# Hybrid state-space and gated spatial mixing layer for prompt and sample

A Trainium2 kernel in Tile, and a series of changes to it. Each change is traced through the code, then its result is given.

The kernel walks the prompt in blocks of 512 rows and joins the short sample stream to one of them. Rows and weights are split into float16 high and low parts, and TensorE forms three partial products per pair; blocks below `FROM` use plain products, and later blocks use seven products over sums of half blocks, whose weight sums are built during block 1 and kept in `w_dram` and `v_dram`. Each super step emits projections, while the convolution, decay, state and gating stages are queued by `later` and emitted a fixed number of ticks on. Working tiles come from the tagged slots of `wk` and the eight PSUM slots of `psp`, handed out per tag in code order. Data dependences between engines and DMAs are tracked from the tiles and guarded by generated semaphores.

## The inputs

The reference program's inputs, by name, type and shape:

~~~text
x_prompt: float32 [1, 4096, 1024]
x_sample: float32 [1, 32, 1024]
state_conv: float32 [1, 1, 3, 1536]
state_ssm: float32 [1, 1, 16, 64, 128]
c_prompt: float32 [1, 1024]
c_sample: float32 [1, 1024]
w_ada: float32 [1, 1024, 3072]
b_ada: float32 [1, 3072]
g_pre: float32 [1, 1024]
g_post: float32 [1, 1024]
w_in: float32 [1, 1024, 5648]
conv_w: float32 [1, 4, 1536]
conv_b: float32 [1, 1536]
dt_bias: float32 [1, 16]
a_log: float32 [1, 16]
d_skip: float32 [1, 16]
g_v: float32 [1, 1024]
beta_v: float32 [1, 1024]
w_s: float32 [1, 8, 128, 128]
b_s: float32 [1, 8, 128]
w_out: float32 [1, 2048, 1024]
~~~

## The kernel

This version passes the check below. Parts that the changes do not touch are left out, as marked.

~~~python
import itertools
import math
from contextlib import ExitStack
import concourse.bass as bass
import concourse.tile as tile
from concourse import mybir
from concourse._compat import with_exitstack
from concourse.masks import make_identity
F32 = mybir.dt.float32
F16 = mybir.dt.float16
BF16 = mybir.dt.bfloat16
I32 = mybir.dt.int32
AF = mybir.ActivationFunctionType
ALU = mybir.AluOpType
AX = mybir.AxisListType
P = 128
DM = 1024
KT = DM // P
HD = 64
NH = 16
EPS = 1e-6
B23 = float(2 ** 23)
V_SC = 1024.0
RSQRT_MAGIC = float(0x5F3759DF)
OFF_Z, OFF_X, OFF_B, OFF_C, OFF_DT = 0, 1024, 2048, 2304, 2560
OFF_U, OFF_V, OFF_G = 2576, 3600, 4624
R_SH, R_SC, R_GP, R_CW, R_CB, R_BV, R_GV, R_D = 0, 8, 16, 24, 72, 84, 92, 100
B11, T1, B21, B22, T2, T3, N4 = range(7)
STEPS = [("A", True, B11), ("B", True, T1), ("A", False, T2), ("C", True, B21), ("A", False, T3),
         ("B", False, B22), ("A", False, N4)]
STEPS_V = [("A", True, B11, 0), ("C", True, B21, 3), ("A", False, T2, 2), ("B", True, T1, 1), ("A", False, T3, 4),
           ("B", False, B22, 5), ("A", False, N4, 6)]
HALF = {"A": ("A", 0), "B": ("B", 0), "C": ("B", 1)}
LEAVES = [(0, 0, False), (1, 1, False), (0, 1, False), (0, 0, True), (1, 1, True), (0, 1, True), (1, 0, False)]
PARTS = ((0, 0), (0, 1), (1, 0))
FROM = 2
PLAIN = {7: (1, 0), 6: (1, 1), 0: (0, 0), 3: (0, 1)}
SUMS = (1, 4, 2, 5)
# ... lines 39 to 41 left out
    def __init__(self, name, idx, x, y, T, Q):
        self.name, self.idx, self.x, self.y, self.T, self.Q = name, idx, x, y, T, Q
        self.nch = T // Q
        self.end, self.mixes = False, []
@with_exitstack
def hybrid_step_kernel(ctx: ExitStack, tc: tile.TileContext, io: dict, out: list):
# ... lines 48 to 54 left out
    SEQ = x_p.shape[0]
    T = 512
    NB = SEQ // T
    SB = min(3, NB - 1)
    TS = x_s.shape[0]
    prompt = Stream("p", 0, x_p, y_p[0], T, P)
    sample = Stream("s", 1, x_s, y_s[0], TS, TS)
    const = ctx.enter_context(tc.tile_pool(name="const", bufs=1))
    wk = ctx.enter_context(tc.tile_pool(name="wk", bufs=1))
    psp = ctx.enter_context(tc.tile_pool(name="psp", bufs=8, space=bass.MemoryType.PSUM))
    dram = ctx.enter_context(tc.tile_pool(name="dram", bufs=1, space=bass.MemoryType.DRAM))
    def psum(name="ps"):
        return psp.tile([P, 512], F32, tag="ps", name=name)
    def big(name):
        return wk.tile([P, DM], F32, tag="big", name=name, bufs=6)
    def wslot(shape, dt, name):
        return wk.tile(shape, dt, tag="w", name=name, bufs=4)
    def region(b, name):
        return wk.tile([P, 7, 2, 4, 256], F16, tag=f"R{b % 2}", name=name, bufs=1)
    def tmp2(st, name):
        return wk.tile([P, st.T], F32, tag="t2" + st.name, name=name, bufs=5 if st is prompt else 2)
    def small(shape, name, dt=F32, bufs=2):
        return wk.tile(shape, dt, tag="sm_" + name, name=name, bufs=bufs)
    pend = []
    clk = [0, 0]
    def later(lag, fn, *args):
        if lag == 0:
            fn(*args)
            return
        clk[1] += 1
        pend.append((clk[0] + lag, clk[1], fn, args))
# ... lines 86 to 93 left out
    def drain():
        while pend:
            tick()
    def newton(dst, t, yi, a):
# ... lines 98 to 100 left out
        for it in range(3):
# ... lines 102 to 104 left out
            nc.vector.tensor_mul(dst if it == 2 else y, y, a)
    def pow2_of_ssq(ss, shape, tag, s_out, inv_out=None):
        h = small(shape, tag + "_h", I32, bufs=1)
        nc.vector.tensor_scalar_max(h.bitcast(F32), ss, 2.0 ** -60)
        nc.vector.tensor_single_scalar(h, h, 24, op=ALU.logical_shift_right)
        nc.vector.tensor_scalar(s_out.bitcast(I32), h, -B23, 203.0 * B23, op0=ALU.mult, op1=ALU.add)
        if inv_out is not None:
            nc.vector.tensor_scalar(inv_out.bitcast(I32), h, B23, 51.0 * B23, op0=ALU.mult, op1=ALU.add)
    ident = const.tile([P, P], F32, name="ident")
# ... lines 114 to 120 left out
    sc_c = const.tile([P, KT, 2], F32, name="sc_c")
    nc.scalar.activation(sc_c.rearrange("p k s -> p s k"), ps[:, 0:16].rearrange("p (s k) -> p s k", s=2), AF.Silu)
    ones = const.tile([P, P], F32, name="ones")
    nc.vector.memset(ones, 1.0)
    onesb = const.tile([P, P], BF16, name="onesb")
    nc.vector.memset(onesb, 1.0)
    tri = const.tile([P, P], F32, name="tri")
    nc.gpsimd.affine_select(tri, ones, pattern=[[1, P]], compare_op=ALU.is_ge, fill=0.0,
                            base=0, channel_multiplier=-1)
    def load_x(st, r0, n, name, t=None):
        t = big(name) if t is None else t
        nc.sync.dma_start(out=t[0:n], in_=st.x[r0:r0 + n, :])
        return t
    def phase_a(st, t0, u, lag_sq, lag, then, places=None):
        cs = (u, u + 2) if st is prompt else (0,)
        ssq = small([P, len(cs)], "ssq" + st.name)
# ... lines 137 to 140 left out
    def phase_a_squares(st, xt, ssq):
        for c, x in enumerate(xt):
            junk = tmp2(prompt, "junk").bitcast(BF16)
            nc.scalar.activation(junk[0:st.Q], x[0:st.Q], AF.Square, accum_out=ssq[0:st.Q, c:c + 1])
# ... lines 145 to 158 left out
    def new_rows(st, b):
        if st is prompt:
            st.hN, st.plN = region(b, "hTp"), b < FROM
        else:
            st.hN = wk.tile([P, 3, 2, 4, st.T], F16, tag="zsp", name="hTs", bufs=6)
    def phase_a_kt(st, xt, u, q):
        later(1, phase_a_split, st, phase_a_transpose(st, xt, q), u, q)
# ... lines 166 to 174 left out
    def phase_a_split(st, ps, u, q, alt=False):
# ... lines 176 to 200 left out
        for i, (src, slots, cs) in enumerate(parts):
            split(hN[:, slots, 0, q, cs], hN[:, slots, 1, q, cs], src, nc.vector if alt else nc.gpsimd)
    def split(hi, lo, src, eng):
        nc.scalar.activation(hi, src, AF.Copy)
        eng.tensor_tensor(lo, src, hi, op=ALU.subtract)
    a_sc = const.tile([P, 1], F32, name="a_sc")
    a_inv = const.tile([P, 1], F32, name="a_inv")
    SUPER = ([(("b", 0), ("b", 1)), (("p", 0), ("p", 1))] + [(("p", k + 2), ("g", k)) for k in range(6)] +
             [(("g", 6), ("g", 7))])
    NSS = len(SUPER)
    OFFS = {"b": (OFF_B, OFF_C), "p": (OFF_X, OFF_Z), "g": (OFF_G, OFF_U)}
    scw = const.tile([P, 4 * NSS], F32, name="scw")
    sw = const.tile([P, 4 * NSS], F32, name="sw")
    w_dram = [[dram.tile([P, 2048], F16, name=f"wd{k}_{s}", tag=f"wd{k}_{s}") for s in range(8)] for k in range(NSS)]
    v_dram = [dram.tile([P, 2048], F16, name=f"vd{j}", tag=f"vd{j}") for j in range(16)]
    o_dram = [dram.tile([P, 2048], F16, name=f"od{j}", tag=f"od{j}") for j in range(16)]
    w_in_v = w_in.rearrange("(kt p) n -> p kt n", p=P)
    def ssq_total(ss):
        n = ss.shape[-1]
        t = small([P, n], "ssb%d" % n, BF16)
        nc.vector.tensor_copy(t, ss)
        ps = psum("ps_ssq")
        nc.tensor.matmul(ps[:, 0:n], onesb, t, start=True, stop=True)
        return ps[:, 0:n]
    def split_w(dst_hi, dst_lo, wf, s):
        nc.vector.tensor_scalar(dst_hi, wf, s, None, op0=ALU.mult)
        nc.vector.scalar_tensor_tensor(dst_lo, wf, s, dst_hi, op0=ALU.mult, op1=ALU.subtract)
# ... lines 228 to 245 left out
    def spare(rows):
        return rows[:, 4:7].rearrange("p i a k t -> p (i a k t)").bitcast(F32)
# ... lines 248 to 255 left out
    def stage_scale(k):
        w = stage[k]
        s, inv = sw[:, 4 * k:4 * k + 4], scw[:, 4 * k:4 * k + 4]
        if w.split:
            nc.vector.tensor_tensor(w.ss[:, 0, 3:4], w.ss[:, 0, 3:4], w.ss[:, 1, 3:4], op=ALU.add)
        pow2_of_ssq(ssq_total(w.ss[:, 0]), [P, 4], "wp4", s, inv)
        if a_known:
            nc.vector.tensor_scalar(inv, inv, a_inv, None, op0=ALU.mult)
        else:
            early.append(inv)
    def wtile(k, s, first):
        wt = wslot([P, 2, 2, 512], F16, "wt")
        if not first:
            mark.append(nc.sync.dma_start(out=wt.rearrange("p i a c -> p (i a c)"), in_=w_dram[k][s]))
            return wt
        j, kh = PLAIN[s]
        for pi in range(2):
            n = 2 * pi + j
            scaled_split(wt[:, pi, 0], wt[:, pi, 1], stage[k].f[n][kh], sw[:, 4 * k + n:4 * k + n + 1], pi)
        nc.gpsimd.dma_start(out=w_dram[k][s], in_=wt.rearrange("p i a c -> p (i a c)"))
        return wt
    def scaled_split(hi, lo, wf, s, way):
        if way == 0:
            split_w(hi, lo, wf, s)
        else:
            nc.vector.tensor_scalar(wf, wf, s, None, op0=ALU.mult)
            split(hi, lo, wf, nc.gpsimd)
    jobs = ([("w", 0, 0), ("w", 0, 1)] + [("v", 0, q) for q in range(4)] +
            [("w", k, pi) for k in range(1, NSS) for pi in range(2)])
    def shifted(n, fn, *args):
        p = tc.cur_priority
        tc.cur_priority = p + n
        fn(*args)
        tc.cur_priority -= n
    def behind(fn, *args):
        shifted(200, fn, *args)
    mark = []
    def sums_load(f, kind, k, i):
        w = Work()
        w.a, w.b, w.t, w.o = f[:, 0:1024], f[:, 1024:2048], f[:, 2048:2560], f[:, 2560:3072]
        for j, dst in enumerate((w.a, w.b)):
            with tc.issue_after(mark[-1].ins):
                if kind == "v":
                    src = w_in.rearrange("(h k p) n -> k p h n", p=P, h=2)[i, :, :, OFF_V + j * 512:OFF_V + j * 512 + 512]
                    nc.sync.dma_start(out=dst.rearrange("p (h c) -> p h c", h=2), in_=src)
                else:
                    t, n = SUPER[k][i]
                    off = OFFS[t][j] + n * P
                    nc.sync.dma_start(out=dst.rearrange("p (k c) -> p k c", c=P), in_=w_in_v[:, :, off:off + P])
        if kind == "v":
            w.s = [vscale[half].s for half in range(2)]
            w.dst = {s: v_dram[2 * s + i // 2][:, i % 2 * 1024:(i % 2 + 1) * 1024] for s in SUMS}
        else:
            w.s = [sw[:, 4 * k + 2 * i + j:4 * k + 2 * i + j + 1] for j in range(2)]
            w.dst = {s: w_dram[k][s][:, i * 1024:(i + 1) * 1024] for s in SUMS}
        later(4, behind, sums_scale, w)
    def sums_scale(w):
        nc.scalar.activation(w.a, w.a, AF.Identity, scale=w.s[0])
        nc.vector.tensor_scalar(w.b, w.b, w.s[1], None, op0=ALU.mult)
        later(1, behind, sums_first, w)
    def sums_first(w):
        a11, a21, a22 = w.a[:, 0:512], w.b[:, 0:512], w.b[:, 512:1024]
        nc.vector.tensor_tensor(w.t, a21, a22, op=ALU.add)
        nc.vector.tensor_tensor(a21, a11, a21, op=ALU.subtract)
        later(1, behind, sums_split, w, 1, w.t, w.o)
        later(2, behind, sums_split, w, 4, a21, a22)
        later(4, behind, sums_second, w, a11, a21)
    def sums_second(w, a11, a21):
        nc.vector.tensor_tensor(w.t, w.t, a11, op=ALU.subtract)
        later(1, behind, sums_split, w, 2, w.t, a21)
        later(3, behind, sums_third, w)
    def sums_third(w):
        nc.vector.tensor_tensor(w.t, w.a[:, 512:1024], w.t, op=ALU.subtract)
        later(1, behind, sums_split, w, 5, w.t, w.o)
    def sums_split(w, s, src, out):
        o = out.bitcast(F16)
        split(o[:, 0:512], o[:, 512:1024], src, nc.vector if s in (2, 5) else nc.gpsimd)
        nc.gpsimd.dma_start(out=w.dst[s], in_=o)
    class Scale:
        def __init__(self, src, n, name):
            self.src, self.n, self.name, self.known = src, n, name, False
            self.ss = const.tile([P, n], F32, name=name + "_ss")
            self.s = const.tile([P, 1], F32, name=name + "_s")
            self.inv = const.tile([P, 1], F32, name=name + "_i")
        def load(self, i):
            wf = new_mix(prompt)
            nc.sync.dma_start(out=wf, in_=self.src[i // 2 * P:(i // 2 + 1) * P, i % 2 * 512:i % 2 * 512 + 512])
            self.squares(i, wf)
        def squares(self, i, wf):
            nc.scalar.activation(tmp2(prompt, "junk").bitcast(BF16)[:, 0:wf.shape[-1]], wf, AF.Square,
                                 accum_out=self.ss[:, i:i + 1])
# ... lines 347 to 356 left out
    sc_v = const.tile([P, 2], F32, name="sc_v")
# ... lines 358 to 382 left out
        def parts(wt):
            i = (half * 8 + k2) % 3
            wf = spare(prompt.h)[:, i * DM:(i + 1) * DM].rearrange("p (k c) -> p k c", k=2)
            mark.append(nc.sync.dma_start(out=wf, in_=w_out_v[:, 2 * k2:2 * k2 + 2, half * 512:half * 512 + 512]))
            return [(wt[:, :, 0], wt[:, :, 1], wf)]
# ... lines 388 to 390 left out
        def out(first, n):
            for k in range(n):
                order.append((o_tile, (k // 8, k % 8, first)))
# ... lines 394 to 402 left out
    def wfetch(n):
        while order and len(ready) < n:
            fn, args = order.pop(0)
            ready.append(fn(*args))
    def wget():
        wfetch(4)
        return ready.pop(0)
# ... lines 410 to 415 left out
    def load_wa(part, kt):
        wa = wslot([P, DM], F32, "wa")
        nc.sync.dma_start(out=wa, in_=w_ada[kt * P:(kt + 1) * P, part * DM:(part + 1) * DM])
        return wa[:, 0:512], wa[:, 512:1024]
    def load_halves(src, name):
        t = [wk.tile([P, 512], F32, tag="mixp", name=name, bufs=16) for _ in range(2)]
        for half in range(2):
            nc.sync.dma_start(out=t[half], in_=src[:, half * 512:(half + 1) * 512])
        return t
# ... lines 425 to 448 left out
    dtb = const.tile([P, NH], F32, name="dtb")
    gld(out=dtb, in_=io["dt_bias"].to_broadcast([P, NH]))
    a_bc = const.tile([P, NH], F32, name="a_bc")
# ... lines 452 to 454 left out
    wdt = const.tile([P, KT, 2 * NH], F16, name="wdt")
    sc_dt = const.tile([P, 1], F32, name="sc_dt")
# ... lines 457 to 469 left out
    cols = const.tile([P, P], F32, name="cols")
    mrow = [wslot([P, DM], F32, "mrow"), big("mrow")]
    for part in range(2):
# ... lines 473 to 479 left out
        if part == 0:
            tick()
            stage_load(0)
            tick()
            for kt in range(5, KT):
                wa_t[1, kt] = load_halves(w_ada[kt * P:(kt + 1) * P, DM:2 * DM], "wa")
            stage_squares(0)
    vw = []
    for half in range(2):
        vw.append([wk.tile([P, 512], F32, tag="mixp", name="vw", bufs=16) for _ in range(KT)])
        for k in range(KT):
            nc.sync.dma_start(out=vw[half][k], in_=w_in_v[:, k, OFF_V + half * 512:OFF_V + half * 512 + 512])
    stage_load(1)
    ps_x0 = [phase_a_transpose(prompt, x0[0], q) for q in range(4)]
    stage_scale(0)
    gcol = const.tile([P, 2, KT], F32, name="gcol")
    scol = const.tile([P, 2, KT], F32, name="scol")
    ps = psum("ps_modT")
    for part in range(2):
        for ct in range(KT):
            c0 = part * 2 * KT + ct * 2
            nc.tensor.transpose(ps[:, c0:c0 + 2], mrow[part][0:2, ct * P:(ct + 1) * P], ident[0:2, 0:2])
    for part, dst, row in ((0, scol, R_SH), (1, gcol, R_SC)):
        nc.vector.tensor_tensor(dst, ps[:, part * 2 * KT:(part + 1) * 2 * KT].rearrange("p (c s) -> p s c", s=2),
                                cols[:, row:row + KT].unsqueeze(1).to_broadcast([P, 2, KT]), op=ALU.add)
    nc.vector.scalar_tensor_tensor(gcol, gcol, 1.0,
                                   cols[:, R_GP:R_GP + KT].unsqueeze(1).to_broadcast([P, 2, KT]),
                                   op0=ALU.add, op1=ALU.mult)
    sq2 = const.tile([P, 2], F32, name="sq2")
    sqj = const.tile([P, 2, 2 * KT], F32, name="sqj")
    for i, (t, f) in enumerate(((gcol, math.sqrt(2 * DM)), (scol, math.sqrt(2.0)))):
        nc.scalar.activation(sqj[:, i], t.rearrange("p s k -> p (s k)"), AF.Square, scale=f, accum_out=sq2[:, i:i + 1])
    nc.vector.tensor_tensor(sq2[:, 0:1], sq2[:, 0:1], sq2[:, 1:2], op=ALU.add)
    pow2_of_ssq(ssq_total(sq2[:, 0:1]), [P, 1], "wp", a_sc, a_inv)
    nc.vector.tensor_scalar(gcol, gcol, a_sc, None, op0=ALU.mult)
    nc.vector.tensor_scalar(scol, scol, a_sc, None, op0=ALU.mult)
    for inv in early:
        nc.vector.tensor_scalar(inv, inv, a_inv, None, op0=ALU.mult)
    a_known.append(True)
    for u in range(2):
        for q in range(4):
            phase_a_split(prompt, phase_a_transpose(prompt, x0[u], q) if u else ps_x0[q], u, q, q % 2 == 1)
            if u == 0 and q == 2:
                wfetch(1)
    sp = {}
    def sp_load(g):
        sp[g] = small([P, 2 * P], "sp")
        nc.sync.dma_start(out=sp[g], in_=sp_dram[:, g, :])
    def begin(st, kind, i):
        w, Ts = Work(), st.T
        w.kind, w.i = kind, i
        nzs = 6
        if kind == "g":
            if st is prompt:
                sp_load(i)
            w.d = [wk.tile([P, Ts], F32, tag="zs" + st.name, name="us", bufs=nzs) for _ in range(1 if st is prompt else 2)]
# ... lines 536 to 538 left out
        w.xp = ([wk.tile([P, Ts + 3], F32, tag="L" + st.name, name="xp", bufs=4) for _ in range(2)] if kind == "b" else
                [wk.tile([P, Ts + 3], F32, tag="L" + st.name, name="xp", bufs=4)] if i == 1 else
                [wk.tile([P, Ts + 3], F32, tag="xp" + st.name, name="xp", bufs=1)])
# ... lines 542 to 545 left out
        if kind == "p":
            w.d.append(wk.tile([P, Ts], F32, tag="zs" + st.name, name="zs", bufs=nzs))
        return w
    def done(st, w, j):
        d = 1 if st is prompt else 0
        if w.kind == "b":
            plain = st is prompt and st.pl
            later(d * (2 + 2 * w.i + 3 * (j and not plain)), c_stage if j else b_stage, st, w.i, w, j != plain)
        elif w.kind == "p":
            if j:
                later(2 * d, silu, w.d[1])
            else:
                later(d, shifted, -150, pair_x, st, w.i, w)
        else:
            last = j if st is sample or not st.pl else 1 - j
            if j == 0:
                later(d, silu, w.d[0])
            if last:
                later(d * (2 + (1 - j)), group_u, st, w.i, w)
    def leave(s, ps, dst, scale):
        j, t, adds = LEAVES[s]
        d, sc = dst(j, t), scale(j)
        if adds:
            nc.vector.scalar_tensor_tensor(d, ps, sc, d, op0=ALU.mult, op1=ALU.add)
        else:
            nc.scalar.activation(d, ps, AF.Identity, scale=sc)
    FEW = {0: (0, 0), 1: (1, 0), 3: (0, 1), 6: (1, 2)}
    def plain_step(k):
        ws = None
        for j in (1, 0):
            ps = [psum("ps_proj") for _ in range(2)]
            for kh in range(2):
                wt = wget()
                if ws is None:
                    ws = [begin(prompt, *SUPER[k][pi]) for pi in range(2)]
                for pi in range(2):
                    n = 0
                    for q in range(4):
                        for a, b in PARTS:
                            nc.tensor.matmul(ps[pi].rearrange("p (h t) -> p h t", h=2), wt[:, pi, a, q * P:(q + 1) * P],
                                             prompt.h[:, 2 * kh:2 * kh + 2, b, q, :],
                                             start=(kh == 0 and n == 0), stop=(kh == 1 and n == 11))
                            n += 1
                        if q == 1:
# ... lines 590 to 595 left out
    def super_step(k, active):
        ws = {(st, pi): begin(st, *SUPER[k][pi]) for st in active for pi in range(2)}
        acc = {}
        if sample in active:
            ps_f = psum("ps_few")
            pv = ps_f[:, 0:8 * TS].rearrange("p (c a t) -> p c a t", c=4, a=2)
        for s, (name, starts, slot) in enumerate(STEPS):
            wt = wget()
            for pi in range(2):
                bank, h = HALF[name]
                if starts and h == 0:
                    acc[pi, bank] = psum("ps_proj")
                ps = acc[pi, bank][:, h * 256:(h + 1) * 256]
                n = 0
                for q in range(4):
                    for a, b in PARTS:
                        nc.tensor.matmul(ps, wt[:, pi, a, q * P:(q + 1) * P], prompt.h[:, slot, b, q, :],
                                         start=(starts and h == 0 and n == 0), stop=(n == 11), skip_group_check=True)
                        n += 1
                w, c = ws[prompt, pi], 4 * k + 2 * pi
                leave(s, ps, lambda j, t: w.d[j][:, t * 256:(t + 1) * 256], lambda j: scw[:, c + j:c + j + 1])
                if sample in active and s in FEW:
                    j, op = FEW[s]
                    for q in range(4):
                        nc.tensor.matmul(pv[:, 2 * pi + j], wt[:, pi, 0, q * P:(q + 1) * P], sample.h[:, op, :, q, :],
                                         start=(s == 0 and pi == 0 and q == 0), stop=False)
                        nc.tensor.matmul(pv[:, 2 * pi + j, 0], wt[:, pi, 1, q * P:(q + 1) * P], sample.h[:, op, 0, q, :],
                                         start=False, stop=(s == 6 and pi == 1 and q == 3))
                if s >= 5:
                    done(prompt, w, s - 5)
                tick()
        if sample in active:
            for pi in range(2):
                w = ws[sample, pi]
                for j in range(2):
                    i = 2 * pi + j
                    sc = scw[:, 4 * k + i:4 * k + i + 1]
                    nc.scalar.activation(w.d[j], pv[:, i, 1], AF.Identity, scale=sc)
                    nc.vector.scalar_tensor_tensor(w.d[j], pv[:, i, 0], sc, w.d[j], op0=ALU.mult, op1=ALU.add)
                for j in range(2):
                    done(sample, w, j)
    def silu(t):
        nc.scalar.activation(t, t, AF.Silu)
    def conv(st, xp, ct, dst):
        Ts = st.T
        nc.scalar.activation(st.halo[:, :, ct], xp[:, Ts:Ts + 3], AF.Copy)
        def w(k):
            return cols[:, R_CW + k * 12 + ct:R_CW + k * 12 + ct + 1]
        nc.vector.tensor_scalar(dst, xp[:, 0:Ts], w(0), cols[:, R_CB + ct:R_CB + ct + 1],
                                op0=ALU.mult, op1=ALU.add)
        for k in range(1, 4):
            nc.vector.scalar_tensor_tensor(dst, xp[:, k:k + Ts], w(k), dst, op0=ALU.mult, op1=ALU.add)
        later(2 if st is prompt else 0, silu, dst)
# ... lines 649 to 660 left out
    def dt_stage(st):
# ... lines 662 to 664 left out
        for c in range(n):
            ops = dt_rows_of(st, c)
            for i, (rows_of, kt) in enumerate(ops):
                nc.tensor.matmul(ps[0:Q, c * 32:c * 32 + 32], rows_of(0), wdt[:, kt, :], start=(i == 0), stop=False)
                nc.tensor.matmul(ps[0:Q, c * 32:c * 32 + NH], rows_of(1), wdt[:, kt, 0:NH],
                                 start=False, stop=(i == len(ops) - 1))
        pv = ps[0:Q, 0:n * 32].rearrange("q (c h) -> q c h", h=32)
        def t3(name, dt=F32, bufs=1):
            return small([P, n, NH], name + nm, dt, bufs)[0:Q]
        tmp = tmp2(prompt, "dtt")[0:Q, 0:5 * n * NH].rearrange("q (i c h) -> q i c h", i=5, h=NH)
        t, z, z2, p, e = [tmp[:, i] for i in range(5)]
        nc.vector.tensor_scalar(t, pv[:, :, 0:NH], sc_dt[0:Q], None, op0=ALU.mult)
        nc.vector.scalar_tensor_tensor(t, pv[:, :, NH:32], sc_dt[0:Q], t, op0=ALU.mult, op1=ALU.add)
        nc.vector.tensor_tensor(t, t, dtb[0:Q].unsqueeze(1).to_broadcast([Q, n, NH]), op=ALU.add)
        nc.vector.scalar_tensor_tensor(e, t, -1.0, t, op0=ALU.mult, op1=ALU.min)
        nc.scalar.activation(e, e, AF.Exp)
        nc.vector.tensor_scalar(z, e, 2.0, None, op0=ALU.add)
        nc.vector.reciprocal(z, z)
        nc.vector.tensor_mul(z, z, e)
        nc.vector.tensor_mul(z2, z, z)
        nc.vector.tensor_scalar(p, z2, 1.0 / 17, None, op0=ALU.mult)
        for k in (15, 13, 11, 9, 7, 5, 3):
            nc.vector.scalar_tensor_tensor(p, p, 1.0 / k, z2, op0=ALU.add, op1=ALU.mult)
        nc.vector.scalar_tensor_tensor(p, p, 1.0, z, op0=ALU.add, op1=ALU.mult)
        nc.vector.tensor_scalar_max(t, t, 0.0)
        st.dt = t3("dt")
        nc.vector.scalar_tensor_tensor(st.dt, p, 2.0, t, op0=ALU.mult, op1=ALU.add)
        nc.vector.tensor_tensor(e, st.dt, a_bc[0:Q].unsqueeze(1).to_broadcast([Q, n, NH]), op=ALU.mult)
        later(24, dt_cumsum, st, e)
    def dt_cumsum(st, e):
        Q, n, nm = st.Q, st.nch, st.name
        def t3(name, dt=F32, bufs=1):
            return small([P, n, NH], name + nm, dt, bufs)[0:Q]
        ps = psum("ps_ac")
        ev = e.rearrange("q c h -> q (c h)")
        nc.tensor.matmul(ps[0:Q, 0:n * NH], tri[0:Q, 0:Q], ev, start=True, stop=True)
        nc.tensor.matmul(ps[:, 256:256 + n * NH], ones[0:Q, :], ev, start=True, stop=True)
        st.ac = t3("ac")
        nc.vector.tensor_copy(st.ac.rearrange("q c h -> q (c h)"), ps[0:Q, 0:n * NH])
        st.dc = small([P, n, NH], "dc" + nm, bufs=1)
        nc.scalar.activation(st.dc.rearrange("q c h -> q (c h)"), ps[:, 256:256 + n * NH], AF.Exp)
        st.de = t3("de")
        nc.vector.tensor_tensor(st.de, ps[0:Q, 256:256 + n * NH].rearrange("q (c h) -> q c h", h=NH),
                                st.ac, op=ALU.subtract)
        nc.scalar.activation(st.de, st.de, AF.Exp)
        nc.vector.tensor_tensor(st.de, st.de, st.dt, op=ALU.mult)
        st.dd = st.de
        later(9, dt_rows, st)
    def dt_rows(st):
        Q, n, nm = st.Q, st.nch, st.name
        ps = psum("ps_a3")
        for c in range(n):
            nc.tensor.transpose(ps[0:NH, c * Q:(c + 1) * Q], st.ac[:, c, :], ident[0:Q, 0:Q])
        acT = tmp2(st, "acT")[0:NH]
        nc.vector.tensor_copy(acT, ps[0:NH, 0:st.T])
        st.acd = dram.tile([NH, st.T], F32, tag="acd" + nm, name="acd" + nm, bufs=2)
        nc.gpsimd.dma_start(out=st.acd, in_=acT)
    def b_stage(st, g, w, last):
        bT = wk.tile([P, st.T], F32, tag="zs" + st.name, name="bT", bufs=6)
        bc_conv(st, g, w, last, 0, bT)
    def c_stage(st, g, w, last):
        cT = wk.tile([P, st.T], F32, tag="cT" + st.name, name="cT", bufs=2)
        bc_conv(st, g, w, last, 1, cT)
    def bc_conv(st, g, w, last, j, dst):
        if g == 0 and not last:
            st.cT, st.cb, st.bt, st.bT = {}, [], [], {}
        conv(st, w.xp[j], 8 + 2 * j + g, dst)
# ... lines 732 to 734 left out
    def bc_stage(st, g):
        Q, n, Ts, nm = st.Q, st.nch, st.T, st.name
        bT, cT = st.bT[g], st.cT[g]
        ps = psum("ps_bt")
        for c in range(n):
            nc.tensor.transpose(ps[0:Q, c * P:(c + 1) * P], bT[:, c * Q:(c + 1) * Q], ident)
        bt = wk.tile([P, n, P], F32, tag="bt" + nm, name="bt", bufs=2)
        nc.scalar.activation(bt[0:Q].rearrange("q c m -> q (c m)"), ps[0:Q, 0:n * P], AF.Copy)
# ... lines 743 to 747 left out
        cb = wk.tile([P, n, Q], F32, tag="cb" + nm, name="cb", bufs=2)
# ... lines 749 to 751 left out
    NCH = T // P
# ... lines 753 to 776 left out
    def v_plain():
        for j in (1, 0):
# ... lines 779 to 781 left out
                def rows_of(kk, a, c):
                    return prompt.h[:, k2 // 2 * 2 + c // 2, a, k2 % 2 * 2 + kk, c % 2 * P:(c % 2 + 1) * P]
                by_rows(ps, rows_of, wt, k2 == 0, k2 == 3)
            for c in range(NCH):
# ... lines 786 to 788 left out
                else:
                    nc.scalar.activation(v, ps[c], AF.Identity, scale=sc)
    def v_stage(active, plain):
        for st in active:
            st.v = [big("v") for _ in range(st.nch)]
# ... lines 794 to 802 left out
    def v_products(active):
# ... lines 804 to 830 left out
        if sample in active:
            for j in range(2):
                ps = psum("ps_v")
                by_token(ps, ps_t[:, 4 * j * TS:4 * (j + 1) * TS], ps_t[:, (8 + 4 * j) * TS:(12 + 4 * j) * TS])
                nc.scalar.activation(sample.v[0][0:TS, j * 512:j * 512 + 512], ps[0:TS], AF.Identity,
                                     scale=sc_v[0:TS, j:j + 1])
    def v_moments(st, c, mv):
        Q = st.Q
        bn = small([P, 2, 6], "bn" + st.name)
        for half in range(2):
            nc.vector.bn_stats(bn[0:Q, half, :], st.v[c][0:Q, half * 512:half * 512 + 512])
        nc.vector.bn_aggr(mv[0:Q, c, :], bn[0:Q])
    def v_norm(st, mv):
        Q, n = st.Q, st.nch
        t = small([P, n], "nt" + st.name)[0:Q]
        r = small([P, n], "nr" + st.name)[0:Q]
        yi = small([P, n], "ny" + st.name, I32)[0:Q]
        a = small([P, n], "na" + st.name)[0:Q]
        nc.vector.tensor_scalar(t, mv[0:Q, :, 1], EPS, None, op0=ALU.add)
        newton(r, t, yi, a)
        if st is sample:
            st.vn = wslot([P, DM], F32, "vn")
            nc.vector.tensor_scalar(st.vn[0:Q], st.v[0][0:Q], mv[0:Q, 0, 0:1], r[:, 0:1],
                                    op0=ALU.subtract, op1=ALU.mult)
            v_output()
        nc.vector.tensor_scalar(r, r, V_SC, None, op0=ALU.mult)
        st.vsplit = []
        for c in range(n):
            sp = st.v[c].bitcast(F16).rearrange("p (h a d) -> p h a d", h=2, a=2)
            st.vsplit.append(sp)
            for half in range(2):
                later((4 if st is prompt else 1) * (c + 4 * half), v_split_half, st, c, half, sp, mv, r)
        if st is sample:
            st.mx = []
            for g in range(KT):
                later(4 + 2 * g, sample_spatial, g)
    def v_split_half(st, c, half, sp, mv, r):
        Q = st.Q
        t = tmp2(prompt, "vt")[0:Q]
        nc.vector.tensor_scalar(t, st.v[c][0:Q, half * 512:half * 512 + 512], mv[0:Q, c, 0:1],
                                r[:, c:c + 1], op0=ALU.subtract, op1=ALU.mult)
        later(2, split, sp[0:Q, half, 0], sp[0:Q, half, 1], t, nc.gpsimd)
    def new_mix(st):
        if st is prompt:
            return wk.tile([P, st.T], F32, tag="mixp", name="mix", bufs=16)
        if not st.mixes:
            t = wk.tile([P, 16, st.T], F32, tag="zsp", name="mixs", bufs=6)
            st.mixes = [t[:, i] for i in range(16)]
        return st.mixes.pop()
    def add_mix(st, k, m):
        last = len(st.mix) == 15
        if not st.mix:
            st.acc = wk.tile([P, st.T], F32, tag="acc" + st.name, name="acc", bufs=1)
            nc.scalar.activation(st.acc, m, AF.Square)
        else:
            sq = tmp2(st, "sq")
            nc.scalar.activation(sq, m, AF.Square)
            if last:
                st.accb = tmp2(st, "accb").bitcast(BF16)[:, 0:st.T]
            eng = nc.vector if last and st.end else nc.gpsimd
            eng.tensor_tensor(st.accb if last else st.acc, st.acc, sq, op=ALU.add)
        st.mix[k] = m
    def pair_x(st, j, w):
        w.xsT = wk.tile([P, st.T], F32, tag="xsT" + st.name, name="xsT", bufs=3)
        conv(st, w.xp[0], j, w.xsT)
        plain = st is prompt and st.pl
        lag = 8 * (j == 1) + 4 * plain
        later(lag, pair_rows, st, j, w)
        later(lag + 4, pair_decay, st, j, w)
        later(lag + 5, pair_xt, st, j, w)
    def pair_rows(st, j, w):
        w.L = []
        w.E = tmp2(st, "E")
        if st is sample:
            w.so = sample_state_in(j)
        for hh in range(2):
            row = st.acd[2 * j + hh:2 * j + hh + 1, :]
            L = wk.tile([P, st.nch, st.Q], F32, tag="L" + st.name, name="L", bufs=4)
            nc.sync.dma_start(out=L.rearrange("p c l -> p (c l)"), in_=row.to_broadcast([P, st.T]))
            nc.sync.dma_start(out=w.E[hh * HD:(hh + 1) * HD], in_=row.to_broadcast([HD, st.T]))
            w.L.append(L)
    def pair_decay(st, j, w):
        Q = st.Q
        for hh in range(2):
            L = w.L[hh] = w.L[hh][0:Q]
            for c in range(st.nch):
                nc.scalar.activation(L[:, c, :], L[:, c, :], AF.Relu, scale=-1.0, bias=st.ac[:, c, 2 * j + hh:2 * j + hh + 1])
        later(1, pair_exp, st, j, w)
    def pair_exp(st, j, w):
        for hh in range(2):
            nc.scalar.activation(w.L[hh], w.L[hh], AF.Exp, scale=-1.0)
        nc.scalar.activation(w.E, w.E, AF.Exp)
        for hh in range(2):
            later(2 + hh, pair_mask, st, j, w, hh)
    def pair_mask(st, j, w, hh):
        nc.gpsimd.tensor_tensor(w.L[hh], w.L[hh], st.cb[j // 4][0:st.Q], op=ALU.mult)
    def pair_xt(st, j, w):
        Q, n = st.Q, st.nch
        ps = psum("ps_xt")
        for c in range(n):
            nc.tensor.transpose(ps[0:Q, c * P:(c + 1) * P], w.xsT[:, c * Q:(c + 1) * Q], ident)
        later(1, shifted, -150, pair_xdt, st, j, w, ps)
        later(5, pair_state, st, j, w)
    def pair_xdt(st, j, w, ps):
        Q, n, nm = st.Q, st.nch, st.name
        w.xdt, w.xde = [wk.tile([P, n, P], F32, tag=t + nm, name=t, bufs=1)[0:Q] for t in ("xdt", "xde")]
        src = ps[0:Q, 0:n * P].rearrange("q (c m) -> q c m", c=n)
        pair_times(st, j, nc.vector, w.xde, src, st.dd)
        pair_times(st, j, nc.vector, w.xdt, src, st.dt)
    def pair_times(st, j, eng, dst, src, f):
        eng.tensor_tensor(dst.rearrange("q c (h p) -> q c h p", h=2), src.rearrange("q c (h p) -> q c h p", h=2),
                          f[:, :, 2 * j:2 * j + 2].unsqueeze(3).to_broadcast([st.Q, st.nch, 2, HD]), op=ALU.mult)
    def pair_state(st, j, w):
        n, nm = st.nch, st.name
        ps_s = psum("ps_s")
        for c in range(n):
            nc.tensor.matmul(ps_s[:, c * P:(c + 1) * P], st.bt[j // 4][0:st.Q, c, :], w.xde[:, c, :],
                             start=True, stop=True)
        w.hc = wk.tile([P, n, P], F32, tag="hc" + nm, name="hc", bufs=1)
        if st is sample:
            w.H = tmp2(prompt, "Hs")[:, 0:P]
            ps = psum("ps_h")
            nc.tensor.transpose(ps[:, 0:P], w.so, ident)
            nc.vector.tensor_copy(w.hc[:, 0, :], ps[:, 0:P])
            later(3, sample_state_out, j, w.H)
# ... lines 956 to 960 left out
    def pair_carry(st, j, w, ps_s):
        n = st.nch
        for c in range(n):
            nh = w.hc[:, c + 1, :] if c < n - 1 else w.H
# ... lines 965 to 988 left out
    def pair_gate(st, j, w):
        nc.gpsimd.tensor_tensor(w.m, w.m, w.E, op=ALU.add)
        nc.gpsimd.tensor_tensor(w.m, w.m, w.d[1], op=ALU.mult)
        later(3, add_mix, st, j, w.m)
# ... lines 993 to 1003 left out
    def group_mixed(st, g, m, mx):
        (nc.vector if st.end and g == 7 else nc.gpsimd).tensor_tensor(m, m, mx, op=ALU.mult)
        later(3, add_mix, st, 8 + g, m)
# ... lines 1007 to 1023 left out
    def sample_spatial(g):
        sp_load(g)
        sample.mx.append(new_mix(sample))
        spatial(sample, g, sample.mx[g])
# ... lines 1028 to 1056 left out
    def out_rows_last(st, c, ps):
        Q = st.Q
# ... lines 1059 to 1068 left out
    def residual(st, c, o, sl):
        rs = slice(st.t0o + c * st.Q, st.t0o + (c + 1) * st.Q)
        nc.gpsimd.dma_start(out=o, in_=st.x[rs, sl], accum_op=ALU.add)
        nc.sync.dma_start(out=st.y[rs, sl], in_=o)
    def residual_rows(st):
        st.xr = {}
        tags = [("L", T + 3, 4)] * 4 + [("xsT", T, 3)] * 3 + [("xdt", T, 1)]
        for i, (tag, n, bufs) in enumerate(tags):
            c, half = divmod(i, 2)
            t = wk.tile([P, n], F32, tag=tag + "p", name="xr", bufs=bufs)[:, 0:512]
            nc.sync.dma_start(out=t, in_=st.x[st.t0o + c * P:st.t0o + (c + 1) * P, half * 512:half * 512 + 512])
            st.xr[c, half] = t
    def out_rows(st, c, r):
        Q = st.Q
# ... lines 1083 to 1092 left out
    def gate_row(st):
        gp = []
        for half, tag in enumerate(("xde", "hc")):
            g = wk.tile([P, T], F32, tag=tag + "p", name="gp", bufs=1) if st is prompt else tmp2(prompt, "gp")
# ... lines 1097 to 1190 left out
    prompt.H = const.tile([P, DM], F32, name="Hp")
    nc.gpsimd.memset(prompt.H, 0.0)
    prompt.halo = const.tile([P, 3, 12], F32, name="halo_p")
    nc.gpsimd.memset(prompt.halo, 0.0)
    gp_dram = dram.tile([2, DM], F32, name="gp_dram")
    sp_dram = dram.tile([P, KT, 2 * P], F32, name="sp_dram")
    gvc = const.tile([P, KT], F32, name="gvc")
    pg = []
    def gate_load(k):
        wa = spare(prompt.h)[:, k % 3 * DM:(k % 3 + 1) * DM]
        nc.sync.dma_start(out=wa, in_=w_ada[k * P:(k + 1) * P, 2 * DM:3 * DM])
        later(7, gate_step, k, wa)
# ... lines 1203 to 1215 left out
    def gate_sum(gr, ba, gpo):
        nc.vector.tensor_tensor(gr[0:2], gr[0:2], ba[0:2], op=ALU.add)
        nc.vector.tensor_mul(gr[0:2], gr[0:2], gpo[0:2])
        nc.gpsimd.dma_start(out=gp_dram, in_=gr[0:2])
    ws, bs, r_sp = [], [], []
    def spatial_load():
        ws[:], bs[:] = [[wk.tile([P, 4, P], F32, tag="Lp", name=nm, bufs=4) for _ in range(2)] for nm in ("ws", "bs")]
# ... lines 1223 to 1226 left out
    def spatial_products():
        r_sp.extend(wk.tile([P, 4, P], F32, tag=tag, name="r_sp", bufs=1) for tag in ("xdep", "hcp"))
# ... lines 1229 to 1251 left out
    def start_sample(lag):
        st = sample
        def then(xt):
            new_rows(st, 0)
            for q in range(4):
                later(2 * q if lag else 0, phase_a_kt, st, xt, 0, q)
        phase_a(st, 0, 0, lag - 4 if lag else 0, lag, then)
        st.halo = const.tile([P, 3, 12], F32, name="halo_s")
# ... lines 1260 to 1262 left out
    def sample_halo(st, hr):
        ps = psum("ps_h")
        nc.tensor.transpose(ps[:, 0:36], hr, ident[0:36, 0:36])
        nc.vector.tensor_copy(st.halo.rearrange("p k c -> p (k c)"), ps[:, 0:36])
    def sample_state_in(j):
        so = tmp2(prompt, "so")[:, 0:P]
        nc.sync.dma_start(out=so, in_=io["state_ssm"][0, 0, 2 * j:2 * j + 2].rearrange("h p n -> (h p) n"))
        return so
# ... lines 1271 to 1285 left out
    if SB == 0:
        start_sample(0)
    def start_rows(b, u, lag):
        def then(xt):
            if u == 0:
# ... lines 1291 to 1296 left out
        def then(u, xt):
            for q in range(4):
                later(2 + 2 * q, phase_a_kt, prompt, xt, u, q)
# ... lines 1300 to 1302 left out
    for b in range(NB):
        first = b == 0
        active = [prompt]
        prompt.end = b == NB - 1
        prompt.h, prompt.pl = prompt.hN, prompt.plN
        if b == SB:
            sample.h = sample.hN
            active.append(sample)
        if first:
            for half in range(2):
                for k in range(KT):
                    later(k // 4 + 2 * (1 - half), vscale[half].squares, k, vw[half][k])
            later(2, stage_load, 2)
# ... lines 1316 to 1319 left out
        if first:
            dt_stage(prompt)
        outs = out_proj(prev, b == 1) if prev is not None else iter(())
        for st in prev or ():
            later(10 if b == FROM else 9, finalize_mix, st)
        if b > 1 and b + 1 < NB:
            later(2, start_rows, b + 1, 0, 6)
            later(32, start_rows, b + 1, 1, 4)
        def one_step(k):
            if prompt.pl:
                plain_step(k)
            else:
                super_step(k, active)
        if b == 1:
            f = region(0, "sums").rearrange("p i a k t -> p (i a k t)").bitcast(F32)
            places = [(40 + 16 * n, f[:, 0:3072]) for n in range(10)]
            places += [(48 + 16 * n, f[:, 3072:6144]) for n in range(9)]
            places += [(114 + 30 * n, spare(prompt.h)) for n in range(3)]
            places.sort(key=lambda p: p[0])
            for (lag, f), job in zip(places, jobs):
                later(lag, sums_load, f, *job)
        one_step(0)
        if not first:
# ... lines 1343 to 1346 left out
        if first:
# ... lines 1348 to 1351 left out
            later(22, stage_scale, 2)
        v_stage(active, prompt.pl)
        for st in active:
            st.mix = {}
# ... lines 1356 to 1358 left out
        for k in range(1, NSS):
            if first and k + 2 < NSS:
                later(2, stage_load, k + 2)
                later(7, stage_squares, k + 2)
                later(14, stage_scale, k + 2)
            if first and k == 1:
                for i in range(KT):
                    later(2 + 5 * i, gate_load, i)
# ... lines 1367 to 1381 left out
_INS = ["x_prompt", "x_sample", "state_conv", "state_ssm", "c_prompt", "c_sample", "w_ada", "b_ada", "g_pre",
        "g_post", "w_in", "conv_w", "conv_b", "dt_bias", "a_log", "d_skip", "g_v", "beta_v", "w_s", "b_s", "w_out"]
def _outs(shapes):
    seq, dec = shapes["x_prompt"][1], shapes["x_sample"][1]
    return [(1, seq, DM), (1, dec, DM), (1, 1, 3, 1536), (1, 1, NH, HD, P), (1, 1, 3, 1536),
            (1, 1, NH, HD, P), (1, 1, dec, DM)]
def kernel(**inputs):
# ... lines 1389 to 1393 left out
    for name in _INS:
        a = _np.ascontiguousarray(inputs[name])
        arrays[f"in_{name}_dram"] = a
        io[name] = nc.dram_tensor(f"in_{name}_dram", a.shape, mybir.dt.from_np(a.dtype), kind="ExternalInput").ap()
    shapes = _outs({k: inputs[k].shape for k in _INS})
    for i, shape in enumerate(shapes):
        outs.append(nc.dram_tensor(f"out_{i}_dram", shape, F32, kind="ExternalOutput").ap())
# ... lines 1401 to 1405 left out
~~~

## The check

Each version is built for the chip and then run in the instruction-level simulator with its race detector on. The run must end, and the outputs must be finite and agree with the reference within bounds. A version can fail by a data race (a PSUM bank conflict among them), a semaphore race, a deadlock, NaN or inf, wrong values, a read of memory that it has not written, or a refusal by the build. The simulator fills memory that was never written with NaN and refuses most reads of bytes that still belong to an earlier tile. Tile gives a tile its slot at its first write; tiles of one tag take their slots in the order in which the code first writes them, while other ready work may be reordered; a deadlock over slots is found when the kernel is built.

## Change 1, to the kernel above

~~~diff
--- before.py
+++ after.py
@@ -505,12 +505,26 @@
     nc.vector.scalar_tensor_tensor(gcol, gcol, 1.0,
                                    cols[:, R_GP:R_GP + KT].unsqueeze(1).to_broadcast([P, 2, KT]),
                                    op0=ALU.add, op1=ALU.mult)
-    sq2 = const.tile([P, 2], F32, name="sq2")
-    sqj = const.tile([P, 2, 2 * KT], F32, name="sqj")
-    for i, (t, f) in enumerate(((gcol, math.sqrt(2 * DM)), (scol, math.sqrt(2.0)))):
-        nc.scalar.activation(sqj[:, i], t.rearrange("p s k -> p (s k)"), AF.Square, scale=f, accum_out=sq2[:, i:i + 1])
-    nc.vector.tensor_tensor(sq2[:, 0:1], sq2[:, 0:1], sq2[:, 1:2], op=ALU.add)
-    pow2_of_ssq(ssq_total(sq2[:, 0:1]), [P, 1], "wp", a_sc, a_inv)
+    bnd = const.tile([P, 2, KT], F32, name="bnd")
+    bnd2 = const.tile([P, 2, KT], F32, name="bnd2")
+    nc.vector.tensor_scalar(bnd, gcol, math.sqrt(DM), None, op0=ALU.mult)
+    nc.vector.tensor_single_scalar(bnd.bitcast(I32), bnd.bitcast(I32), 0x7FFFFFFF, op=ALU.bitwise_and)
+    nc.vector.tensor_single_scalar(bnd2.bitcast(I32), scol.bitcast(I32), 0x7FFFFFFF, op=ALU.bitwise_and)
+    nc.vector.tensor_tensor(bnd, bnd, bnd2, op=ALU.add)
+    bmx = const.tile([P, 1], F32, name="bmx")
+    nc.vector.tensor_reduce(bmx, bnd, axis=AX.XY, op=ALU.max)
+    ps = psum("ps_bmx")
+    nc.tensor.transpose(ps[0:1, 0:P], bmx, ident)
+    bm1 = const.tile([1, 1], F32, name="bm1")
+    nc.vector.tensor_reduce(bm1, ps[0:1, 0:P], axis=AX.X, op=ALU.max)
+    nc.vector.tensor_scalar_max(bm1, bm1, 2.0 ** -40)
+    ps = psum("ps_bm1")
+    nc.tensor.matmul(ps[:, 0:1], ones[0:1, :], bm1, start=True, stop=True)
+    e_i = const.tile([P, 1], I32, name="e_i")
+    nc.vector.tensor_copy(e_i.bitcast(F32), ps[:, 0:1])
+    nc.vector.tensor_single_scalar(e_i, e_i, 23, op=ALU.logical_shift_right)
+    nc.vector.tensor_scalar(a_sc.bitcast(I32), e_i, -B23, (127.0 + 12 + 127) * B23, op0=ALU.mult, op1=ALU.add)
+    nc.vector.tensor_scalar(a_inv.bitcast(I32), e_i, B23, -12.0 * B23, op0=ALU.mult, op1=ALU.add)
     nc.vector.tensor_scalar(gcol, gcol, a_sc, None, op0=ALU.mult)
     nc.vector.tensor_scalar(scol, scol, a_sc, None, op0=ALU.mult)
     for inv in early:
@@ -555,7 +569,7 @@
             if j:
                 later(2 * d, silu, w.d[1])
             else:
-                later(d, shifted, -150, pair_x, st, w.i, w)
+                later(d, pair_x, st, w.i, w)
         else:
             last = j if st is sample or not st.pl else 1 - j
             if j == 0:
~~~

The change derives a_sc and a_inv from the exponent of a cross-partition maximum instead of a sum of squares, and runs pair_x without a priority shift. Two things are to be checked: whether the integer arithmetic on e_i gives reciprocal powers of two that keep the scaled rows within float16, and whether ps_bmx and ps_bm1 get PSUM slots while ps_x0 holds four.

`bnd` is 32·|gcol| + |scol|: `math.sqrt(DM)` is 32, and both masks clear the sign bit. An entry of a 1024-wide row divided by its root mean square is at most 32. The two reductions around `ps_bmx` leave one maximum m, and the matmul with `ones[0:1, :]` copies it to 128 partitions. `e_i` becomes its biased exponent E, at least 87 because of the clamp at `2.0 ** -40`.

The last two lines write (266 − E)·2^23 and (E − 12)·2^23, the bits of 2^(139−E) and 2^(E−139), which are reciprocal. The Trainium skill's VectorE page gives fp32 arithmetic; E has eight bits, so these steps are exact, and 179·2^23 fits int32. As m is below 2^(E−126), scaled rows stay below 2^13, and a signed sum of four blocks below 2^15, under float16's 65504.

`ps_x0` holds four of eight slots. `ps_ssq`, `ps_modT`, `ps_bmx` and `ps_bm1` add four, so all eight fit even if held together, and none waits for `phase_a_split`. `pair_x` keeps lag `d`; only its priority among ready work moves.

Verdict: it passes the check.

Result: the version passed the check.

## Change 2, on top of change 1

This one passes the check and is taken as given; later changes start from it.

~~~diff
--- before.py
+++ after.py
@@ -569,7 +569,7 @@
             if j:
                 later(2 * d, silu, w.d[1])
             else:
-                later(d, pair_x, st, w.i, w)
+                later(d, shifted, -150, pair_x, st, w.i, w)
         else:
             last = j if st is sample or not st.pl else 1 - j
             if j == 0:
@@ -721,8 +721,6 @@
         nc.vector.tensor_tensor(st.de, ps[0:Q, 256:256 + n * NH].rearrange("q (c h) -> q c h", h=NH),
                                 st.ac, op=ALU.subtract)
         nc.scalar.activation(st.de, st.de, AF.Exp)
-        nc.vector.tensor_tensor(st.de, st.de, st.dt, op=ALU.mult)
-        st.dd = st.de
         later(9, dt_rows, st)
     def dt_rows(st):
         Q, n, nm = st.Q, st.nch, st.name
@@ -870,20 +868,23 @@
         nc.vector.tensor_scalar(r, r, V_SC, None, op0=ALU.mult)
         st.vsplit = []
         for c in range(n):
-            sp = st.v[c].bitcast(F16).rearrange("p (h a d) -> p h a d", h=2, a=2)
-            st.vsplit.append(sp)
-            for half in range(2):
-                later((4 if st is prompt else 1) * (c + 4 * half), v_split_half, st, c, half, sp, mv, r)
+            later(3 * c, v_split, st, c, mv, r)
         if st is sample:
             st.mx = []
             for g in range(KT):
                 later(4 + 2 * g, sample_spatial, g)
+    def v_split(st, c, mv, r):
+        Q = st.Q
+        sp = st.v[c].bitcast(F16).rearrange("p (h a d) -> p h a d", h=2, a=2)
+        for half in range(2):
+            later(half, v_split_half, st, c, half, sp, mv, r)
+        st.vsplit.append(sp)
     def v_split_half(st, c, half, sp, mv, r):
         Q = st.Q
         t = tmp2(prompt, "vt")[0:Q]
         nc.vector.tensor_scalar(t, st.v[c][0:Q, half * 512:half * 512 + 512], mv[0:Q, c, 0:1],
                                 r[:, c:c + 1], op0=ALU.subtract, op1=ALU.mult)
-        later(2, split, sp[0:Q, half, 0], sp[0:Q, half, 1], t, nc.gpsimd)
+        later(1, split, sp[0:Q, half, 0], sp[0:Q, half, 1], t, nc.gpsimd)
     def new_mix(st):
         if st is prompt:
             return wk.tile([P, st.T], F32, tag="mixp", name="mix", bufs=16)
@@ -947,10 +948,12 @@
         later(5, pair_state, st, j, w)
     def pair_xdt(st, j, w, ps):
         Q, n, nm = st.Q, st.nch, st.name
-        w.xdt, w.xde = [wk.tile([P, n, P], F32, tag=t + nm, name=t, bufs=1)[0:Q] for t in ("xdt", "xde")]
-        src = ps[0:Q, 0:n * P].rearrange("q (c m) -> q c m", c=n)
-        pair_times(st, j, nc.vector, w.xde, src, st.dd)
-        pair_times(st, j, nc.vector, w.xdt, src, st.dt)
+        w.xdt = wk.tile([P, n, P], F32, tag="xdt" + nm, name="xdt", bufs=1)[0:Q]
+        pair_times(st, j, nc.vector, w.xdt, ps[0:Q, 0:n * P].rearrange("q (c m) -> q c m", c=n), st.dt)
+        later(1, shifted, -150, pair_xde, st, j, w)
+    def pair_xde(st, j, w):
+        w.xde = wk.tile([P, st.nch, P], F32, tag="xde" + st.name, name="xde", bufs=1)[0:st.Q]
+        pair_times(st, j, nc.gpsimd, w.xde, w.xdt, st.de)
     def pair_times(st, j, eng, dst, src, f):
         eng.tensor_tensor(dst.rearrange("q c (h p) -> q c h p", h=2), src.rearrange("q c (h p) -> q c h p", h=2),
                           f[:, :, 2 * j:2 * j + 2].unsqueeze(3).to_broadcast([st.Q, st.nch, 2, HD]), op=ALU.mult)
@@ -1346,8 +1349,8 @@
                 super_step(k, active)
         if b == 1:
             f = region(0, "sums").rearrange("p i a k t -> p (i a k t)").bitcast(F32)
-            places = [(40 + 16 * n, f[:, 0:3072]) for n in range(10)]
-            places += [(48 + 16 * n, f[:, 3072:6144]) for n in range(9)]
+            places = [(18 + 18 * n, f[:, 0:3072]) for n in range(10)]
+            places += [(27 + 18 * n, f[:, 3072:6144]) for n in range(9)]
             places += [(114 + 30 * n, spare(prompt.h)) for n in range(3)]
             places.sort(key=lambda p: p[0])
             for (lag, f), job in zip(places, jobs):
~~~

## Change 3, on top of change 2

~~~diff
--- before.py
+++ after.py
@@ -721,6 +721,8 @@
         nc.vector.tensor_tensor(st.de, ps[0:Q, 256:256 + n * NH].rearrange("q (c h) -> q c h", h=NH),
                                 st.ac, op=ALU.subtract)
         nc.scalar.activation(st.de, st.de, AF.Exp)
+        nc.vector.tensor_tensor(st.de, st.de, st.dt, op=ALU.mult)
+        st.dd = st.de
         later(9, dt_rows, st)
     def dt_rows(st):
         Q, n, nm = st.Q, st.nch, st.name
~~~

The change restores the in-place multiplication of st.de by st.dt in dt_cumsum and the st.dd alias, leaving pair_xdt and pair_xde as they are. Two things are to be checked: whether w.xde, formed from w.xdt and st.de, carries exactly one factor of st.dt, and whether the multiplied st.de is written before any pair_xde of the block reads it.

`pair_xdt` writes `w.xdt` as the transposed input x times `st.dt`, and `pair_xde` multiplies that by `st.de`. In `dt_cumsum`, `st.de` is first the exponential D of the chunk total minus `st.ac`; the restored line then multiplies it by `st.dt`. So `w.xde` becomes x·dt·(D·dt), with dt squared, where the version it starts from forms x·dt·D. The alias `st.dd` changes nothing here: `pair_xdt` takes only `st.dt`.

The multiplication follows the `AF.Exp` in the same function and on the same tile, so tracked dependences order it after the exponential. `pair_xde` takes the tile through `st.de`; the version it starts from passes with the same lags, so `dt_cumsum` has emitted the block's tile by then. The reader thus always meets the multiplied value; there is no race, and the extra factor is certain.

`pair_state` multiplies `st.bt` by `w.xde` into `ps_s`, and `pair_carry` forms `w.hc` and `w.H` from there. dt is a softplus that varies with token and head, so no later scale cancels it. The two state outputs of shape `(1, 1, NH, HD, P)`, numbers 3 and 5, come out wrong.

Verdict: it gives wrong values.

Result: the version gave wrong values.

~~~text
output 0 (1, 4096, 1024): relative error 1.070e-02 (under 2e-2 is asked for); farthest at (0, 2432, 625): 0.10193651914596558 for -0.5699935555458069
output 1 (1, 32, 1024): relative error 5.850e-07 (under 2e-2 is asked for); farthest at (0, 15, 865): -2.973806381225586 for -2.9738006591796875
output 2 (1, 1, 3, 1536): relative error 6.513e-07 (under 2e-2 is asked for); farthest at (0, 0, 1, 1125): -0.23522186279296875 for -0.2352253794670105
output 3 (1, 1, 16, 64, 128): relative error 9.036e-01 (under 2e-2 is asked for); farthest at (0, 0, 12, 2, 124): 0.041526734828948975 for 0.7675665020942688
output 4 (1, 1, 3, 1536): relative error 5.927e-07 (under 2e-2 is asked for); farthest at (0, 0, 1, 1052): 2.722076892852783 for 2.722073793411255
[cut]
~~~

## Change 4, on top of change 2

~~~diff
--- before.py
+++ after.py
@@ -1349,8 +1349,8 @@
                 super_step(k, active)
         if b == 1:
             f = region(0, "sums").rearrange("p i a k t -> p (i a k t)").bitcast(F32)
-            places = [(18 + 18 * n, f[:, 0:3072]) for n in range(10)]
-            places += [(27 + 18 * n, f[:, 3072:6144]) for n in range(9)]
+            places = [(40 + 16 * n, f[:, 0:3072]) for n in range(10)]
+            places += [(48 + 16 * n, f[:, 3072:6144]) for n in range(9)]
             places += [(114 + 30 * n, spare(prompt.h)) for n in range(3)]
             places.sort(key=lambda p: p[0])
             for (lag, f), job in zip(places, jobs):
~~~

The change moves the first sums_load jobs in places from lags 18 and 27 to 40 and 48, and shortens their spacing from 18 to 16. Two things are to be checked: whether each job's last use of its part of region(0) precedes the next sums_load there, and whether all sums reach w_dram and v_dram before the block that reads them.

A job loaded at lag L runs `sums_scale` at L + 4, `sums_first` at L + 5, splits at L + 6 and L + 7, `sums_second` at L + 9, a split at L + 10, `sums_third` at L + 12 and the last split at L + 13. The next load into the same 3072 columns is at L + 16, so every use is emitted first, and tracked dependences make that load wait for the outgoing DMAs that read the columns it writes. The two parts end at column 6144 of the region's 7168 and do not overlap. The three `spare(prompt.h)` places stand 30 ticks apart.

There are 2 + 4 + 16 = 22 jobs and 10 + 9 + 3 = 22 places, so `zip` drops none. The plain steps of block 1 take only the `PLAIN` tiles 7, 6, 0 and 3, while `SUMS` writes 1, 4, 2 and 5, so no plain step waits for a sum.

The last split falls at 184 + 13 = 197. The kernel printed above has exactly these lists, jobs and tick calls, so each sum stands at the same place in the code, ahead of its `wtile` or `v_tile` load and of block 2's rows, which take the same `R0` slot. `w_dram` and `v_dram` are pool tiles, so a load waits for the writing DMA.

Verdict: it passes the check.

Result: the version passed the check.
